# A change to a kernel

A Trainium2 kernel in raw Bass. Each change is traced through the code before it is run; then its result is given, and at the end why.

## The inputs

From the reference program:

~~~python
D_MODEL = 1024
BATCH = 1
SEQ = 512
DEPTH = 2
N_HEADS = 16
HEAD_DIM = 64
A_HEADS = 8
B_HEADS = 8
MOBA_BLOCK = 256
MOBA_TOPK = 3
MOBA_Q_CHUNK = 64
IDX_HEADS = 16
IDX_DIM = 64
DSA_TOPK_MAX = 256
DSA_Q_CHUNK = 128
DILATED_PATTERNS = ((128, 1), (512, 4), (2048, 16))
REL_BUCKETS = 32
REL_MAX_DIST = 128
D_FF = 2816
CONV_WIDTH = 3
RMS_EPS = 1e-6
DEPTH_2 = 1
CTX_LEN = 256
GRID_W = 64
BRANCH_WIDTH = 512
N_BRANCH = 3
A_KV_HEADS = 2
WINDOW = 128
B_KV_HEADS = 2
C_HEADS = 4
C_DK = 128
C_DV = 128
CHUNK = 64
BLOCK = 128
CONV_W = 3
ROPE_THETA = 10000.0
AXIS_ROPE_DIM = HEAD_DIM // 2
N_MOD = 6
EPS = 1e-6
NEG_BIG = -1e30
PROJ_SIZES = (A_HEADS * HEAD_DIM, A_KV_HEADS * HEAD_DIM, A_KV_HEADS * HEAD_DIM,
              B_HEADS * HEAD_DIM, B_KV_HEADS * HEAD_DIM, B_KV_HEADS * HEAD_DIM,
              C_HEADS * C_DK, C_HEADS * C_DK, C_HEADS * C_DK, C_HEADS * C_DV, C_HEADS * C_DV,
              N_BRANCH * D_MODEL)
PROJ_WIDTH = sum(PROJ_SIZES)
def setup_inputs(seed=0):
    out = dict(first_inputs(seed))
    for name, value in second_inputs(seed + 1).items():
        if name != "x":
            out[name + "_2"] = value
    return out
def setup_inputs(seed=0):
    import zlib
    import numpy as np
    out = dict(_drawn_inputs(seed))
    spreads = {}
    factors = {'idx_k_norm': 4.696,
     'attn_norm': 2.96,
     'final_norm': 2.809,
     'ctx_2': 4.4,
     'b_mod_2': 2.826,
     'norm_mix_2': 7.284,
     'norm_ffn_2': 9.971,
     'sink_a_2': 8.0,
     'qn_b_2': 8.0,
     'kn_b_2': 8.0,
     'gn_c_2': 8.0,
     'b_dw_2': 23.633}
    for name, (base, spread) in spreads.items():
        noise = np.random.default_rng([zlib.crc32(name.encode()), seed]).standard_normal(out[name].shape)
        drawn = base * np.exp(spread * noise) if base else spread * noise
        out[name] = jnp.asarray(drawn.astype(out[name].dtype))
    for name, factor in factors.items():
        out[name] = (out[name] * factor).astype(out[name].dtype)
    return out
~~~

## The kernel

This version passes the check below. Parts that the changes do not touch are left out, as marked.

~~~python
import math
from contextlib import ExitStack
import numpy as np
import concourse.bass as bass
from concourse import mybir
F = mybir.dt.float32
R = mybir.dt.float32r
U8 = mybir.dt.uint8
ALU = mybir.AluOpType
ACT = mybir.ActivationFunctionType
AX = mybir.AxisListType
S = 512
D = 1024
KD = 8
DFF = 2816
HALF = 11
# ... lines 17 to 38 left out
MERGE = [(2 * p + j, br) for p in range(4) for br in range(3) for j in range(2)]
EARLY = ((0, 4), (4, 5), (5, 6), (6, 7), (7, 12))
N_EARLY = 12
def gate_unit(n):
    m, br = MERGE[n]
# ... lines 44 to 68 left out
    for n, (m, br) in enumerate(MERGE):
# ... lines 70 to 83 left out
    def up(self, step, by=1):
        self.n += by
        self.value[step] = self.n
        return self.sem, by
    def at(self, step):
        return self.sem, 0 if self.counting else self.value[step]
# ... lines 90 to 97 left out
        self.do, self.seen = do, {}
    def wait_ge(self, sem, value):
        if self.seen.get(id(sem), 0) < value:
            self.do.wait_ge(sem, value)
            self.seen[id(sem)] = value
# ... lines 103 to 106 left out
def build_in(nc, t, out, ctx):
# ... lines 108 to 115 left out
    def sb(name, shape, dt=F, at=None):
        n = int(np.prod(shape[1:])) * (1 if dt == U8 else 4)
        n = (n + 63) // 64 * 64
        if at is None:
            off = top[0]
            top[0] += n
        else:
            off = at
        assert off + n <= nc.sbuf_usable_end, (name, off + n)
        return nc.alloc_sbuf_tensor_at(name, list(shape), dt, offset=off)
    psum = ctx.enter_context(nc.psum_tensor("psum", [128, 4096], F))
    ps = [psum[:, i * 1024:i * 1024 + 1024] for i in range(4)]
    bank = [psum[:, i * 512:i * 512 + 512] for i in range(8)]
# ... lines 129 to 136 left out
    XT = sb("XT", [128, KD, S])
    hH = sb("hH", [128, KD, S], R)
    hL = sb("hL", [128, KD, S], R)
    NR, NH = 3, 3
# ... lines 141 to 149 left out
    sq = [sb(f"sq{i}", [128, S]) for i in range(2)]
# ... lines 151 to 155 left out
    ssum = sb("ssum", [128, S])
    mark1 = top[0]
# ... lines 158 to 178 left out
    top[0] = mark1
    gH = sb("gH", [128, HALF, S], R)
    gL = sb("gL", [128, HALF, S], R)
# ... lines 182 to 184 left out
    cbc1 = sb("cbc1", [128, D])
    ctx_at = top[0]
    mjunk = sb("mjunk", [128, D])
    ctxT = sb("ctxT", [128, KD, CTX], at=ctx_at)
    sq_eps = sb("sq_eps", [128, S], at=ctx_at)
    top[0] = ctx_at + 8192
    cbc = [sb("cbc0", [128, D]), cbc1]
# ... lines 192 to 199 stand in the diff
    hcH = sb("hcH", [128, KD, CTX], R, at=hc_at)
    hcL = sb("hcL", [128, KD, CTX], R, at=hc_at + 8192)
    top[0] = mark1
    mixed2 = sb("mixed2", [128, 8, S])
    yc_at = top[0]
    yc = sb("yc", [128, 4, S])
    mark3 = top[0]
# ... lines 207 to 236 left out
    lfH, lfL = sb("lfH", [128, 6, 128], R), sb("lfL", [128, 6, 128], R)
# ... lines 238 to 242 left out
    Z = [in_blocks(ssum[:, :]), in_blocks(hf[1][:, :])]
    scT = in_blocks(hf[0][:, :])
    qa = [in_blocks(sq[i][:, :]) for i in range(2)]
    st8 = [sb(f"st{i}", [128, 3, 128], at=tails[3 + i]) for i in range(3)]
    f6 = sb("f6", [128, 2, 6], at=mark4 + 8192)
    f6r = sb("f6r", [128, 6], at=mark4 + 8192 + 64)
    e4f = E4[:, :, :, :].rearrange("p a b c -> p (a b c)")
# ... lines 250 to 262 stand in the diff
        return XT[:, n, :] if n < 7 else XT[:, 7, :] if n == 11 else hcG[:, n - 7, :]
    def state(d, c):
        n_ = 4 * d + c
# ... lines 266 to 280 left out
    d_rope, d_park, d_back = several("d_rope", 2), signal("d_park"), several("d_back", 4)
    w_hi, w_lo, gemm = signal("w_hi"), signal("w_lo"), signal("gemm")
    ev_a, ev_v = signal("ev_a"), signal("ev_v")
    eps_s, x_s, sq_s, ss_v, ss_p, tot = (signal(x) for x in ("eps_s", "x_s", "sq_s", "ss_v", "ss_p", "tot"))
# ... lines 285 to 296 left out
    cv_a, cv_v, sg_a, sg_p, gh_s, gl_s = (signal(x) for x in ("cv_a", "cv_v", "sg_a", "sg_p", "gh_s", "gl_s"))
# ... lines 298 to 301 left out
    hn_s, hn_mm, hn_ln, hn_rs, hn_x = (signal(x) for x in ("hn_s", "hn_mm", "hn_ln", "hn_rs", "hn_x"))
    t6_mm, t6_c = signal("t6_mm"), signal("t6_c")
    g_k, g_fa, g_fv, g_fe, g_lt, g_lh, g_ll = (signal("g_" + x) for x in ("k", "fa", "fv", "fe", "lt", "lh", "ll"))
    g_kt, g_cu, g_e, g_kd, g_dc, g_E, g_kv, g_st = (
        signal("g_" + x) for x in ("kt", "cu", "e", "kd", "dc", "E", "kv", "st"))
# ... lines 307 to 309 left out
    g_oc, g_ty, g_tz = signal("g_oc"), signal("g_ty"), signal("g_tz")
    y_h, y_lv, y_lp, m_g, m_v, m_p, m_h, m_l, fin_s = (
        signal(x) for x in ("y_h", "y_lv", "y_lp", "m_g", "m_v", "m_p", "m_h", "m_l", "fin_s"))
    units = weight_units()
    at = {u: n for n, u in enumerate(units)}
# ... lines 315 to 321 stand in the diff
            return wHx[apart[n]][:]
        if n in apart and buf is wLb:
            return wLx[apart[n]][:]
        return buf[n % 3][:, :kt * nc_]
# ... lines 326 to 334 left out
    def ac_high(ac, n):
        if n < len(units):
            ac.wait_ge(*d_raw[n % NR].at(n))
# ... lines 338 to 344 stand in the diff
            ve.wait_ge(*w_hi.at(n))
            ve.do.tensor_tensor(flat_of(wLb, n), flat_of(rawb, n), flat_of(wHb, n).bitcast(F),
                                ALU.subtract).then_inc(*w_lo.up(n))
    def pe_steps(pe, n, parts, group):
        H, L, kt = tiles_of(wHb, n), tiles_of(wLb, n), size(n)[0]
        pe.wait_ge(*low_at(n))
        for k in range(kt):
            for high, low, o, ready in parts:
                ready(k)
                pe.do.matmul(o, H[:, k, :], high(k), start=k == 0, stop=False)
                pe.do.matmul(o, H[:, k, :], low(k), start=False, stop=False)
                ins = pe.do.matmul(o, L[:, k, :], high(k), start=False, stop=k == kt - 1)
            if k == kt - 1:
                ins.then_inc(*gemm.up(n))
            if k % group == group - 1:
                yield
    def pe_unit(pe, n, *parts):
        for _ in pe_steps(pe, n, parts, size(n)[0]):
            pass
    def tiles(z):
        return lambda k: z[:, k, :]
    def norm_ready(pe, z, split):
        def ready(k):
            pe.wait_ge(*hl_v.at((z, k, 1) if z == "ffn2" else (z, k)))
        return tiles(split[0]), tiles(split[1]), ready
    def h_part(pe, z, o):
        high, low, ready = norm_ready(pe, z, (hH, hL))
        return high, low, o, ready
    def c_part(pe, o):
        high, low, ready = norm_ready(pe, "ctx", (hcH, hcL))
# ... lines 375 to 380 left out
    def add_square(lane, own, z, k, n):
# ... lines 382 to 384 left out
        lane.do.tensor_tensor(ssum[:, :n], ssum[:, :n], sq[k % 2][:, :n], ALU.add).then_inc(*own.up((z, k)))
    def pe_total(pe, z, n):
        pe.wait_ge(*(ss_v if z == "attn0" else ss_p).at((z, 5)))
        pe.do.matmul(bank[7][:, :n], C("ones"), ssum[:, :n], start=True, stop=False)
        pe.wait_ge(*sq_s.at((z, 6)))
        pe.do.matmul(bank[7][:, :n], C("ones"), sq[0][:, :n], start=False, stop=False)
        pe.wait_ge(*sq_s.at((z, 7)))
        pe.do.matmul(bank[7][:, :n], C("ones"), sq[1][:, :n], start=False, stop=True).then_inc(*tot.up(z))
    def ac_scale(ac, z, n, to=rs):
        ac.wait_ge(*tot.at(z))
        ac.wait_ge(*eps_s.at(0))
        ac.do.activation(to[:, :n], bank[7][:, :n], ACT.Ln, scale=1.0 / D,
# ... lines 397 to 403 stand in the diff
        ac.wait_ge(*ss_p.at((z, k - 2)))
        ac.do.activation(sq[k % 2][:, tokens(t)], xt(k)[:, tokens(t)], ACT.Square).then_inc(*sq_s.up((z, k, t)))
    def po_half_square(po, z, k, t):
        po.wait_ge(*sq_s.at((z, k, t)))
        po.wait_ge(*ss_p.at((z, 5) if k == 6 else (z, 6, t)))
        po.do.tensor_tensor(ssum[:, tokens(t)], ssum[:, tokens(t)], sq[k % 2][:, tokens(t)],
                            ALU.add).then_inc(*ss_p.up((z, k, t)))
    def pe_half_total(pe, z, k, t):
# ... lines 412 to 414 left out
        ins = pe.do.matmul(bank[7][:, tokens(t)], C("ones"), ssum[:, tokens(t)], start=True, stop=k == 7)
        if k == 7:
            ins.then_inc(*tot.up((z, t)))
    def pe_end_total(pe, z):
        pe.wait_ge(*sq_s.at((z, 7, 1)))
        pe.do.matmul(bank[7][:, tokens(1)], C("ones"), sq[1][:, tokens(1)], start=False, stop=True).then_inc(*tot.up((z, 1)))
    def ac_half_scale(ac, z, t):
        ac.wait_ge(*tot.at((z, t)))
        ac.wait_ge(*eps_s.at(0))
        ac.do.activation(rs[:, tokens(t)], bank[7][:, tokens(t)], ACT.Ln, scale=1.0 / D,
# ... lines 425 to 431 stand in the diff
                if t == 0:
                    pe.wait_ge(*low_at(n))
                    pe.wait_ge(*x_s.at((key, m - 3)))
# ... lines 435 to 441 stand in the diff
                for k in range(last + 1):
                    pe_tile(pe, n, part, k, t == 1 and k == last, half_a.up((key, m)) if t == 0 and k == last else None)
                    if (t, m, k) == (1, 6, 5):
                        pe_half_total(pe, z, 7, 0)
                    elif (t, m, k) == (1, 7, 9):
                        pe_half_total(pe, z, 6, 1)
    def ve_half_tile(ve, key, n, m, t, scale):
        ve.wait_ge(*(gemm.at(n) if t else half_a.at((key, m))))
        ve.wait_ge(*x_before(key, m))
        x_ = xt(m)[:, tokens(t)]
        ve.do.scalar_tensor_tensor(x_, bank[tile_banks[m, t]][:, tokens(t)], scale, x_, ALU.mult,
                                   ALU.add).then_inc(*x_s.up((key, m) if t else (key, m, 0)))
# ... lines 454 to 462 left out
    def ve_half_low(ve, k, t):
        ve.wait_ge(*hh_s.at(("ffn2", k, t)))
        ve.do.scalar_tensor_tensor(hL[:, k, tokens(t)], hf[k % 2][:, tokens(t)], shift_f(k),
                                   hH[:, k, tokens(t)].bitcast(F), ALU.add, ALU.subtract).then_inc(*hl_v.up(("ffn2", k, t)))
    def ac_gain(ac, z, k):
        ac.do.activation(hH[:, k, :], xt(k), ACT.Identity, scale=M(z, k, k + 1)).then_inc(*hh_s.up((z, k)))
    def ve_gain(ve, z, k):
        ve.wait_ge(*hh_s.at((z, k)))
        ve.do.scalar_tensor_tensor(hL[:, k, :], xt(k), M(z, k, k + 1), hH[:, k, :].bitcast(F), ALU.mult,
                                   ALU.subtract).then_inc(*hl_v.up((z, k)))
# ... lines 473 to 558 left out
        return next(x for x in fill[layer] if x.kind == kind and x.c == p)
# ... lines 560 to 567 left out
    def layer_order(a):
        if a.layer == 1:
            out_ = [("ticks", 24)]
            per = [(3, 3)] * 28 + [(2, 2)] * 6 + [(0, 0)]
            last = 8 + 32
        else:
            out_ = [("ticks", 80)]
# ... lines 575 to 582 left out
    def follow(a, ticks, steps, index=None, keep=None):
        for what, n in layer_order(a):
# ... lines 585 to 597 left out
    def pe_fill(pe, layer):
# ... lines 599 to 603 left out
        def mixed(half):
            def ready(k):
                pe.wait_ge(*at_low.at((attn[layer].key, 4 * half + k)))
            return lambda k: mixH[:, 4 * half + k, :], lambda k: mixL[:, 4 * half + k, :], ready
        for x in fill[layer]:
# ... lines 609 to 612 left out
            if x.kind == "wo":
                high, low, ready = mixed(x.half)
# ... lines 615 to 823 left out
    def wide_parts(s, u):
        g, _, i = wide_at(s)
# ... lines 826 to 914 left out
    def ac_wide(ac):
        for s in range(wide_n + 2):
# ... lines 917 to 934 left out
            if s >= 2 and (s - 2) % 4 == 3:
                q = s - 2
                g, c, _ = wide_at(q)
# ... lines 938 to 981 left out
        for n, _ in enumerate(steps):
# ... lines 983 to 1125 left out
    def po_masked(po, a):
        steps = [s for s in range(32) if is_masked(a, s)]
# ... lines 1128 to 1159 left out
    def po_squares(po, z, m, n=S):
# ... lines 1161 to 1217 left out
    def pe_ffn(pe, layer):
        up, down, z = f"up{layer}", f"dn{layer}", normed[layer]
# ... lines 1220 to 1223 left out
        for half in range(2):
            for j in range(HALF):
                n = half * HALF + j
                for what, u, b in (("v", n, j % 2), ("g", 22 + n, 2 + j % 2)):
# ... lines 1228 to 1234 left out
                    elif layer == 2:
                        pe.wait_ge(*x_s.at(("wout", 7)))
                    elif what == "v":
                        pe.wait_ge(*at_m.at((attn[layer].key, 31, 1)))
                    else:
                        pe.wait_ge(*x_s.at(((f"wo{layer}", 1), 7)))
# ... lines 1241 to 1243 left out
            def ready(k, half=half):
                pe.wait_ge(*gl_s.at((layer, half, k)))
            for m in range(8):
                if layer == 2 and half == 1 and m >= 6:
                    continue
                if m >= 3:
                    pe.wait_ge(*x_s.at(((down, half), m - 3)))
                elif half == 1:
                    pe.wait_ge(*x_s.at(((down, 0), (6, 7, 5)[m])))
                else:
                    pe.wait_ge(*(x_s.at(("wout", (6, 7, 5)[m])) if layer == 2 else at_low.at((attn[layer].key, 7))))
                steps = pe_steps(pe, at[down, half * 8 + m], [(tiles(gH), tiles(gL), bank[4 + m % 3], ready)], 1)
                if m == 0:
                    first = steps
                if m < 2:
                    for _ in range(HALF - 1):
                        next(steps)
                if layer == 1 and half == 1 and m == 7:
                    for _ in range(HALF - 2):
                        next(steps)
                    pe_end_sums(pe)
                if m:
                    for x in (first, steps) if m == 1 else (steps,):
                        for _ in x:
                            pass
                if layer == 1 and half == 0 and m == 4:
# ... lines 1270 to 1277 stand in the diff
        pe.wait_ge(*ss_p.at(("end1", 5)))
        pe.do.matmul(bank[7], C("ones"), ssum[:], start=True, stop=False)
        pe.wait_ge(*sq_s.at(("end1", 6)))
        pe.do.matmul(bank[7], C("ones"), sq[0][:], start=False, stop=False)
        pe.wait_ge(*x_s.at((("dn1", 1), 5)))
        pe.wait_ge(*sgv.at("eps"))
        pe.do.matmul(bank[6], C("ones"), ssum_g[:], start=True, stop=False)
    def pe_last_sums(pe):
        pe.wait_ge(*sg2.at(7))
        pe.do.matmul(bank[6], C("ones"), hf[0][:], start=False, stop=False)
        pe.wait_ge(*sg2.at("eps"))
# ... lines 1289 to 1297 stand in the diff
                    lambda k: pe.wait_ge(*hl_v.at(("ffn2", k, t))))
        for n, _ in ns:
            pe.wait_ge(*low_at(n))
        for k in range(KD):
            for n, b in ns:
# ... lines 1303 to 1309 stand in the diff
                    pe_tile(pe, n, part(b, 1), k, k == KD - 1)
    def ac_ffn(ac, layer):
        up, down, z = f"up{layer}", f"dn{layer}", normed[layer]
# ... lines 1313 to 1316 left out
        else:
            ac_half_scale(ac, z, 0)
            ac.wait_ge(*x_s.at(("wout", 6)))
            ac_half_square(ac, z, 6, 1)
            for k in range(KD):
                ac_half_high(ac, k, 0)
                if k == 2:
                    ac.wait_ge(*x_s.at(("wout", 7)))
                    ac_half_square(ac, z, 7, 1)
            ac_half_scale(ac, z, 1)
            for k in range(KD):
                ac_half_high(ac, k, 1)
        j0 = (TAPS2 if layer == 2 else TAPS1)[0][1]
        for half in range(2):
            for j in range(HALF):
# ... lines 1332 to 1338 stand in the diff
                        ac.wait_ge(*gemm.at(at[up, u]))
                    m = n - 2 if j >= 2 else (10, 9)[j] if half else None
                    if m is not None:
# ... lines 1342 to 1347 left out
                ac.wait_ge(*cv_v.at((layer, n, "g")))
                if m is not None:
                    ac.wait_ge(*gl_s.at((layer, m // HALF, m % HALF)))
                ac.do.activation(sg[q][:], cg_[q][:], ACT.Silu).then_inc(*sg_a.up((layer, n)))
                ac.wait_ge(*sg_p.at((layer, n)))
                if half == 1:
                    ac.wait_ge(*gemm.at(at[down, 7]))
                ac.do.activation(gH[:, j, :], sg[q][:], ACT.Copy).then_inc(*gh_s.up((layer, n)))
# ... lines 1356 to 1366 left out
            for m in range(8):
                if layer == 2 and half == 1 and m >= 6:
                    ac.wait_ge(*x_s.at(((down, 1), m, 0)))
# ... lines 1370 to 1375 left out
                if half == 1:
# ... lines 1377 to 1393 left out
                    if layer == 0:
                        ac.wait_ge(*gemm.at(at["up0", 43]))
# ... lines 1396 to 1405 left out
    def ve_ffn(ve, layer, scale=None):
        up, down, z = f"up{layer}", f"dn{layer}", normed[layer]
# ... lines 1408 to 1412 left out
        else:
            ve.wait_ge(*m_p.at((7, 2)))
            for t in range(2):
# ... lines 1416 to 1422 left out
                ve_half_low(ve, KD - 1, t)
        for half in range(2):
            for j in range(HALF):
                n = half * HALF + j
                q = j % 2
                for what, u, b, dst in (("v", n, q, cv), ("g", 22 + n, 2 + q, cg_)):
                    d, of_ = dst[q], bank[b]
                    if layer < 2:
                        of_ = scaled[what]
                        ve.wait_ge(*gemm.at(at[up, u]))
# ... lines 1433 to 1439 stand in the diff
                        to, of = (d[:, off:], of_[:, :S - off]) if off > 0 else (d[:, :S + off], of_[:, -off:])
                        if i:
                            ve.wait_ge(*cv_v.at((layer, n, what, 0)))
                        ve.do.scalar_tensor_tensor(to, of, w_, to, ALU.mult, ALU.add).then_inc(
                            *cv_v.up((layer, n, what) if i else (layer, n, what, 0)))
                if layer < 2:
                    ve_mods(ve, layer, mod_units(layer, half, j))
            for m in range(8):
                n = at[down, half * 8 + m]
                if layer == 2 and half == 1 and m >= 6:
                    ve_half_tile(ve, (down, 1), n, m, 0, scale(m))
# ... lines 1451 to 1455 left out
                else:
                    ve.wait_ge(*gemm.at(n))
                    ve.wait_ge(*x_before((down, half), m))
                    ve.do.scalar_tensor_tensor(xt(m), bank[4 + m % 3], scale(m), xt(m), ALU.mult,
                                               ALU.add).then_inc(*x_s.up(((down, half), m)))
                if not (layer == 1 and half == 1 and m == 7):
                    ve_low(ve, n + 3)
                if half == 1 and layer == 1 and 0 < m < 7:
# ... lines 1464 to 1466 left out
                    ve.do.tensor_tensor(ssum_g[:], ssum_g[:], hf[0][:], ALU.add).then_inc(*sgv.up(m))
# ... lines 1468 to 1471 left out
                if half == 1 and layer == 1 and m == 6:
                    ve.wait_ge(*sgv.at(6))
                    ve.wait_ge(*ss_p.at(("end1", 5)))
                    ve.do.scalar_tensor_tensor(ssum_g[:], ssum[:], EPS, ssum_g[:], ALU.mult, ALU.add).then_inc(*sgv.up("sum"))
# ... lines 1476 to 1519 left out
    def sp_ffn(sp, layer):
        up, down = f"up{layer}", f"dn{layer}"
# ... lines 1522 to 1607 left out
    def ac_head_square(ac, key):
        src, _, _, squares, _, _ = head_rows(key)
        ac.do.activation(squares, src, ACT.Square).then_inc(*hn_s.up(key))
    def pe_head_sum(pe, key):
        _, _, _, squares, _, b = head_rows(key)
        pe.wait_ge(*hn_s.at(key))
        pe.do.matmul(b, C("blk"), squares, start=True, stop=True).then_inc(*hn_mm.up(key))
    def ac_head_log(ac, key):
        _, _, _, _, factor, b = head_rows(key)
        ac.wait_ge(*hn_mm.at(key))
        ac.do.activation(factor, b, ACT.Ln, scale=1.0 / 64, bias=eps_t[:, 0:1]).then_inc(*hn_ln.up(key))
# ... lines 1619 to 1621 left out
        ac.do.activation(factor, factor, ACT.Exp, scale=-0.5).then_inc(*hn_rs.up(key))
    def ve_head(ve, key):
        src, _, gain, _, factor, _ = head_rows(key)
# ... lines 1625 to 1627 left out
    def pe_tile(pe, n, part, k, last=False, tell=None):
        high, low, o, ready = part
        H, L, kt = tiles_of(wHb, n), tiles_of(wLb, n), size(n)[0]
# ... lines 1631 to 1646 left out
    def pe_block2(pe):
        ns = [unit2(*x) for x in front2]
# ... lines 1649 to 1657 left out
        for slot in range(KD + 4):
# ... lines 1659 to 1663 left out
        for k, _ in enumerate(pe_steps(pe, unit2("v", 1, 0), [h_part(pe, "mix2", bank[0]), c_part(pe, bank[1][:, :CTX])], 1)):
# ... lines 1665 to 1674 left out
        for k, _ in enumerate(pe_steps(pe, unit2("q", 0, 0), [h_part(pe, "mix2", bank[6])], 1)):
# ... lines 1676 to 1679 left out
        for k, _ in enumerate(pe_steps(pe, unit2("q", 0, 1), [h_part(pe, "mix2", bank[0])], 1)):
# ... lines 1681 to 1684 left out
        for k, _ in enumerate(pe_steps(pe, unit2("q", 0, 2), [h_part(pe, "mix2", bank[2])], 1)):
# ... lines 1686 to 1690 left out
        for k, _ in enumerate(pe_steps(pe, unit2("q", 0, 3), [h_part(pe, "mix2", bank[1])], 1)):
# ... lines 1692 to 1694 left out
    def ac_evict2(ac, kind, g, c):
# ... lines 1696 to 1700 left out
        to = vtmp[g][:, 0:S] if kind == "v" else ktmp[g]
# ... lines 1702 to 1710 left out
        ac.do.activation(qtmp[c], bank[b], ACT.Copy, scale=(-0.125, 1.0)[g]).then_inc(*ev_a.up(n))
# ... lines 1712 to 1747 left out
        ve.do.tensor_tensor(sc1[:, 48:56], gm, M("final"), ALU.mult).then_inc(*bl.up("gmf"))
# ... lines 1749 to 1788 left out
            ve.do.scalar_tensor_tensor(xt(k), xt(k), M("final", k, k + 1), rs[:], ALU.mult,
                                       ALU.mult).then_inc(*x_s.up(("fin1", k)))
    def po_block2(po):
        ffn1_done(po)
        for key in ropes2:
# ... lines 1794 to 1825 left out
    def ac_queries(ac):
        for c in range(4):
            for i in range(4):
                if i == 3:
# ... lines 1830 to 1832 left out
                    ac.wait_ge(*hn_mm.at(query_before(("q", 1, c))))
# ... lines 1834 to 1868 left out
    def g_order():
        out_ = [("ticks", 0, 6), ("fb", 0, 0), ("ticks", 0, 99)]
# ... lines 1871 to 1895 stand in the diff
        f, v, q, b, s = [(at["win", n + h], x) for n, x in ((16, "f"), (24, "v"), (12, "q"), (20, "b"), (28, "s"))]
        return [f, v, b, q, s] if h else [q, f, v, b, s]
# ... lines 1898 to 1906 left out
        return ev_a.at(n if what in "qsg" else (n, "ctx"))
    def pe_heads(pe, h):
# ... lines 1909 to 1911 left out
        for n, what in fill_units(h):
# ... lines 1913 to 1916 left out
            elif what == "f" and h >= 2:
                pe.wait_ge(*hn_ln.at(("t", h - 2)))
# ... lines 1919 to 1930 left out
        for n, what in fill_units(h):
# ... lines 1932 to 1963 left out
        for n, what in fill_units(h):
# ... lines 1965 to 1970 left out
    def ticks(gens, make, lane, h, n):
        if h not in gens:
            gens[h] = make(lane, h)
        for _ in range(n):
# ... lines 1975 to 1979 left out
    def pe_tail(pe, h):
        pe.wait_ge(*hn_s.at(("t", h)))
        pe.wait_ge(*g_cp.at((h, 1, 7)))
        pe.do.matmul(tail_bank(h), C("ones"), sq[0][:], start=True, stop=True).then_inc(*hn_mm.up(("t", h)))
    def ac_tail_square(ac, h):
        ac.wait_ge(*g_o.at(h))
        ac.do.activation(sq[0][:], bank[2], ACT.Square).then_inc(*hn_s.up(("t", h)))
# ... lines 1987 to 1991 left out
    def ac_tail(ac, h):
        ac.wait_ge(*hn_mm.at(("t", h)))
        if h:
            ac.wait_ge(*g_tz.at(h - 1))
        ac.do.activation(rs[:], tail_bank(h), ACT.Ln, scale=1.0 / 128, bias=eps_t[:, 0:1]).then_inc(*hn_ln.up(("t", h)))
        ac.wait_ge(*hn_ln.at(("t", h)))
        ac.do.activation(rs[:], rs[:], ACT.Exp, scale=-0.5).then_inc(*hn_rs.up(("t", h)))
    def ve_tail(ve, h):
        ve.wait_ge(*hn_rs.at(("t", h)))
        if h < 3:
            ve.do.tensor_tensor(rs[:], XT[:, 7, :], rs[:], ALU.mult).then_inc(*g_ty.up(h))
        else:
            ve.do.scalar_tensor_tensor(rs[:], bank[2], M("gn"), rs[:], ALU.mult, ALU.mult).then_inc(*g_ty.up(h))
    def po_tail(po, h):
        po.wait_ge(*g_ty.at(h))
        po.wait_ge(*ev_a.at(at["win", 28 + h]))
        po.do.tensor_tensor(yc[:, h, :], yc[:, h, :], rs[:], ALU.mult).then_inc(*g_tz.up(h))
    def ac_split(ac, c):
        ac.do.activation(yH(c), branch(c), ACT.Copy).then_inc(*y_h.up(c))
    def ve_split(ve, c):
        ve.wait_ge(*y_h.at(c))
        ve.do.tensor_tensor(yL[:, c, :], branch(c), yH(c).bitcast(F), ALU.subtract).then_inc(*y_lv.up(c))
# ... lines 2014 to 2131 left out
    def ac_recurrence(ac, gens):
        g_begin(ac)
        for x in order_g:
            what, h, d = x[0], x[1], x[2] if len(x) > 2 else None
            if what == "ticks":
# ... lines 2137 to 2148 stand in the diff
                    ac_sigmoid(ac, n)
            elif what == "fb":
                ac.wait_ge(*g_fv.at((h, d, 1)))
# ... lines 2152 to 2160 left out
            elif what == "lf":
                ac.wait_ge(*g_lt.at((h, d)))
                ac.do.activation(lfH[:, 0:4, :], b3(bank[4], 4), ACT.Copy).then_inc(*g_lh.up((h, d, 0)))
                ac.do.activation(lfH[:, 4:6, :], b3(bank[5][:, :CTX], 2), ACT.Copy).then_inc(*g_lh.up((h, d, 1)))
# ... lines 2165 to 2173 left out
            elif what == "decay":
                grp = x[3]
                for c in range(4):
                    ac.wait_ge(*g_dc.at((h, d, grp, c)))
# ... lines 2178 to 2208 left out
    def ve_recurrence(ve, gens):
        g_begin(ve)
        scored = None
        for x in order_g:
            what, h, d = x[0], x[1], x[2] if len(x) > 2 else None
            if what == "ticks":
                ticks(gens, ve_heads, ve, h, d)
            elif what == "fb":
                if (h, d) == (0, 0):
# ... lines 2218 to 2224 stand in the diff
                ve.do.tensor_tensor(lfL[:, 0:4, :], b3(bank[4], 4), lfH[:, 0:4, :].bitcast(F),
                                    ALU.subtract).then_inc(*g_ll.up((h, d, 0)))
                ve.wait_ge(*g_lh.at((h, d, 1)))
                ve.do.tensor_tensor(lfL[:, 4:6, :], b3(bank[5][:, :CTX], 2), lfH[:, 4:6, :].bitcast(F),
                                    ALU.subtract).then_inc(*g_ll.up((h, d, 1)))
            elif what == "v6":
# ... lines 2231 to 2237 stand in the diff
            elif what == "kt":
                ve.wait_ge(*g_kt.at((h, d)))
                ve.wait_ge(*g_e.at((h, d, 0)))
# ... lines 2241 to 2244 left out
            elif what == "state":
                first, second = ((4, 5), (5, 4))[d]
                s0 = (0, 3)[d]
                if x[3] == 0:
# ... lines 2249 to 2254 left out
                    ve.do.scalar_tensor_tensor(state(d, s0), state(d, s0), f6[:, d, second:second + 1], b128(3, second - 4),
                                               ALU.mult, ALU.add).then_inc(*g_st.up((h, d, 1)))
                    continue
                for i, c in enumerate(((0, 1, 2), (3, 2, 1))[d]):
                    to = c + (1, -1)[d]
                    ve.wait_ge(*g_st.at((h, d, 1 + i)))
                    ve.do.scalar_tensor_tensor(state(d, to), state(d, c), f6[:, d, c:c + 1], b128(2, c),
                                               ALU.mult, ALU.add).then_inc(*g_st.up((h, d, 2 + i)))
# ... lines 2263 to 2267 left out
            elif what == "qa":
                ve.wait_ge(*g_E.at((h, d, 0, 3)))
                ve.wait_ge(*ev_a.at(at["win", 12 + h]))
                if h:
                    ve.wait_ge(*g_o.at(h - 1))
                    ve.wait_ge(*hn_mm.at(("t", h - 1)))
# ... lines 2274 to 2290 left out
    def po_recurrence(po):
        g_begin(po)
        for x in order_g:
# ... lines 2294 to 2296 left out
            elif what == "zp":
# ... lines 2298 to 2300 left out
                po.do.tensor_tensor(Z[0], in_blocks(kcc[0][:, 0:S]), in_blocks(kcc[1][:, 0:S]), ALU.add).then_inc(*g_zi.up(h))
# ... lines 2302 to 2309 left out
    def sp_recurrence(sp):
        g_begin(sp)
        sp.do.dma_start(e4f, t["decay"].rearrange("p a b -> p (a b)")).then_inc(*d_dec.up(0, 16))
        sp.wait_ge(*bl.at("dec"))
        sp.do.dma_start(lmf, t["lmask"]).then_inc(*d_lm.up(0, 16))
        for n, _ in fill_units(0)[-3:]:
# ... lines 2316 to 2319 left out
    def pe_merge(pe):
        for n, (m, br) in enumerate(MERGE):
            z = n % 2
            def ready(k, br=br):
                pe.wait_ge(*y_lv.at(4 * br + k))
            if n >= N_EARLY:
                pe.wait_ge(*m_g.at(MERGE[n - 2]))
# ... lines 2327 to 2329 left out
            if n >= 2:
                pe.wait_ge(*m_v.at(MERGE[n - 2]))
            else:
# ... lines 2333 to 2353 stand in the diff
                ac.wait_ge(*g_tz.at(3))
                ac_split(ac, 11)
            if n >= N_EARLY:
                ac_high(ac, at[gate_unit(n)] + 3)
                ac.wait_ge(*gemm.at(at[gate_unit(n)]))
                if n >= N_EARLY + 2:
                    ac.wait_ge(*m_v.at(MERGE[n - 2]))
                ac.do.activation(gt[z][:], bank[z], ACT.Sigmoid).then_inc(*m_g.up((m, br)))
# ... lines 2362 to 2370 stand in the diff
            ac.wait_ge(*x_s.at(("wout", m)))
            if m == 0:
                ac.wait_ge(*m_v.at((7, 2)))
            ac_square(ac, "ffn2", m, xt(m))
        for m in (6, 7):
# ... lines 2376 to 2388 stand in the diff
                ve_low(ve, at[gate_unit(n)] + 3)
            ve_low(ve, at["wbr", 8 * br + m] + 3)
# ... lines 2391 to 2407 stand in the diff
            ve.wait_ge(*x_before("wout", m))
            ve.do.scalar_tensor_tensor(xt(m), bank[4 + m % 3], modT[:, 16 + m, 0:1], xt(m), ALU.mult,
                                       ALU.add).then_inc(*x_s.up(("wout", m)))
            ve_low(ve, n + 3)
        ve_wout_half(ve, 6, 0)
# ... lines 2413 to 2436 stand in the diff
            for m in (6, 7):
                po_half_square(po, "ffn2", m, t)
    def sp_merge(sp):
        for n, (m, br) in enumerate(MERGE):
# ... lines 2441 to 2451 stand in the diff
    def tensor_program(pe):
        follow(E0, pe_fill(pe, 0), pe_pairs(pe, E0), lambda n: pe_index(pe, n))
        pe_ffn(pe, 0)
# ... lines 2455 to 2458 left out
        beside(pe_wide(pe), lambda: ticks(gens, pe_heads, pe, 0, 1))
# ... lines 2460 to 2462 left out
    def scalar_program(ac):
# ... lines 2464 to 2477 left out
        for m in (6, 7):
            ac.wait_ge(*x_s.at((("dn2", 1), m)))
# ... lines 2480 to 2525 left out
        for n, _ in fill_units(0)[:-3]:
# ... lines 2527 to 2544 left out
    def _(e):
        sync_program(Lane(e))
    @blk.tensor
    def _(e):
        tensor_program(Lane(e))
    @blk.vector
    def _(e):
        vector_program(Lane(e))
    @blk.scalar
    def _(e):
        scalar_program(Lane(e))
    @blk.gpsimd
    def _(e):
# ... lines 2558 to 2579 left out
        up = tt_ >= mid
# ... lines 2581 to 2611 left out
def pack(w, kt=None):
# ... lines 2613 to 2665 left out
def kernel(**inputs):
# ... lines 2667 to 2672 left out
    t["park"] = nc.dram_tensor("park", (128, KD, S), F, kind="Internal").ap()
# ... lines 2674 to 2679 left out
~~~

## The check

Each version is built for the chip and then run in the instruction-level simulator with its race detector on. The run must end, and the outputs must be finite and agree with the reference within bounds. A version can fail by a data race, a semaphore race, a deadlock, NaN or inf, wrong values, a read of memory that it has not written, or a refusal by the build. The simulator fills memory that was never written with NaN and refuses most reads of bytes that still belong to an earlier tile.

## Change 1, to the kernel above

~~~diff
--- before.py
+++ after.py
@@ -192,8 +192,8 @@
     mbuf = [sb(f"mbuf{i}", [128, D]) for i in range(4)]
     rc = sb("rc", [128, CTX])
     hx = [sb(f"hx{i}", [128, CTX]) for i in range(2)]
-    wHx, wLx = [[sb(f"w{x}x{i}", [128, D], R, at=mark1 + HALF * S * 4 + 6144 + 4096 * (2 * i + (x == "L")))
-                 for i in range(2)] for x in "HL"]
+    wHx, wLx = [[sb(f"w{x}x{i}", [128, D], R, at=mark1 + (HALF * S * 4, 0)[i == 2] + 6144 + 4096 * (2 * (i % 2) + (x == "L")))
+                 for i in range(3)] for x in "HL"]
     ssum_g = hf[1]
     scaled = {"v": hf[0], "g": hf[1]}
     hc_at = mark1 + 2 * HALF * S * 4
@@ -250,13 +250,14 @@
     lmf = e4f[:, 0:15 * 128].rearrange("p (m n) -> p m n", m=15)
     yHs = [sb(f"yH{i}", [128, 4, S], R, at=x) for i, x in enumerate((hc_at, mark3, mark4))]
     yL = sb("yL", [128, 12, S], R, at=mark1)
-    acc = [ssum, sb("acc1", [128, S], at=mark3 + 8192)]
+    acc1 = sb("acc1", [128, S], at=mark3 + 8192)
     assert mark3 + 8192 + 2048 <= mark4
     hcG = sb("hcG", [128, 4, S], at=hc_at + 8192)
     top[0] = hc_at + 16384
     mH = sb("mH", [128, KD, S], R)
     mLs = [sb(f"mL{k}", [128, S], R) for k in range(7)] + [sb("mL7", [128, S], R, at=hc_at + 8192)]
     gt, tmp = sq, hf
+    accs = [ssum[:], acc1[:], XT[:, 0, :], XT[:, 1, :], ssum[:], acc1[:], hcG[:, 1, :], hcG[:, 2, :]]
     def yH(c):
         return yHs[c // 4][:, c % 4, :]
     def gate_at(n):
@@ -315,7 +316,12 @@
     def size(n):
         name = units[n][0]
         return KTS[name], (16 if name == "wi" else 128)
-    apart = {at["up2", 22]: 0, at["up2", 1]: 1}
+    apart = {at["up2", 22]: 0, at["up2", 1]: 1, at["up2", 23]: 2}
+    def unit_before(n):
+        n -= NH
+        while n in apart:
+            n -= NH
+        return n
     def flat_of(buf, n):
         kt, nc_ = size(n)
         if n in apart and buf is wHb:
@@ -338,7 +344,7 @@
             if n in apart:
                 ac.wait_ge(*gemm.at(at["wout", 0]))
             elif n >= NH:
-                ac.wait_ge(*gemm.at(n - NH))
+                ac.wait_ge(*gemm.at(unit_before(n)))
             ac.do.activation(flat_of(wHb, n), flat_of(rawb, n), ACT.Copy).then_inc(*w_hi.up(n))
     def ve_low(ve, n):
         if n < len(units):
@@ -397,7 +403,7 @@
                          bias=eps_t[:, 0:1]).then_inc(*rs_ln.up(z))
         ac.wait_ge(*rs_ln.at(z))
         ac.do.activation(to[:, :n], to[:, :n], ACT.Exp, scale=-0.5).then_inc(*rs_s.up(z))
-    tile_banks = {(6, 0): 4, (7, 0): 5, (6, 1): 6, (7, 1): 3}
+    tile_banks = {(6, 0): 4, (7, 0): 5, (6, 1): 6, (7, 1): 4}
     def tokens(t):
         return slice(256 * t, 256 * t + 256)
     def ac_half_square(ac, z, k, t):
@@ -425,7 +431,7 @@
                          bias=eps_t[:, 0:1]).then_inc(*rs_ln.up((z, t)))
         ac.wait_ge(*rs_ln.at((z, t)))
         ac.do.activation(rs[:, tokens(t)], rs[:, tokens(t)], ACT.Exp, scale=-0.5).then_inc(*rs_s.up((z, t)))
-    def pe_last_tiles(pe, z, key, ns, high, low, ready, free):
+    def pe_last_tiles(pe, z, key, ns, high, low, ready):
         for t in range(2):
             for m in (6, 7):
                 n = ns[m - 6]
@@ -435,7 +441,7 @@
                 elif m == 6:
                     pe.wait_ge(*x_s.at((key, 5)))
                 else:
-                    free()
+                    pe.wait_ge(*x_s.at((key, 6, 0)))
                 part = (lambda k, t=t: high(k)[:, tokens(t)], lambda k, t=t: low(k)[:, tokens(t)],
                         bank[tile_banks[m, t]][:, tokens(t)], ready)
                 last = size(n)[0] - 1
@@ -1270,8 +1276,7 @@
                     pe.wait_ge(*rs_ln.at("ffn1"))
                     pe_total(pe, "ctx", CTX)
         if layer == 2:
-            pe_last_tiles(pe, "final", (down, 1), (at[down, 14], at[down, 15]), tiles(gH), tiles(gL), ready,
-                          lambda: pe.wait_ge(*cv_v.at((2, 20, "g"))))
+            pe_last_tiles(pe, "final", (down, 1), (at[down, 14], at[down, 15]), tiles(gH), tiles(gL), ready)
             pe_end_total(pe, "final")
     def pe_end_sums(pe):
         pe.wait_ge(*rs_ln.at("ctx"))
@@ -1289,9 +1294,11 @@
         pe.do.matmul(bank[6], C("ones"), sq_eps[:], start=False, stop=True).then_inc(*rr_mm.up(0))
         pe.wait_ge(*sq_s.at(("end1", 7)))
         pe.do.matmul(bank[7], C("ones"), sq[1][:], start=False, stop=True).then_inc(*tot.up("end1"))
-    first_units = {(0, "v"): 0, (0, "g"): 2, (1, "v"): 1}
+    first_units = {(0, "v"): 0, (0, "g"): 2, (1, "v"): 1, (1, "g"): 3}
     def pe_first_units(pe):
         pe.wait_ge(*m_v.at((7, 2)))
+        pe.wait_ge(*g_ty.at(3))
+        pe.wait_ge(*hn_ln.at(("t", 3)))
         ns = [(at["up2", n if what == "v" else 22 + n], b) for (n, what), b in first_units.items()]
         def part(b, t):
             return (lambda k: hH[:, k, tokens(t)], lambda k: hL[:, k, tokens(t)], bank[b][:, tokens(t)],
@@ -1303,7 +1310,7 @@
                 pe_tile(pe, n, part(b, 0), k)
             if k == 2:
                 pe_half_total(pe, "ffn2", 7, 1)
-        for slot in range(KD + 4):
+        for slot in range(KD + 2 * len(ns) - 2):
             for i, (n, b) in enumerate(ns):
                 if 0 <= slot - 2 * i < KD:
                     k = slot - 2 * i
@@ -1332,7 +1339,8 @@
                 n = half * HALF + j
                 q = j % 2
                 for what, u, b, dst in (("v", n, q, cv), ("g", 22 + n, 2 + q, cg_)):
-                    ac_high(ac, at[up, u] + 3)
+                    if at[up, u] + 3 not in apart:
+                        ac_high(ac, at[up, u] + 3)
                     if layer < 2:
                         ac.wait_ge(*up_s.at((layer, n, what)))
                     else:
@@ -1433,7 +1441,8 @@
                         if n:
                             ve.wait_ge(*cv_v.at((layer, n - 1, what)))
                         ve.do.tensor_tensor(of_[:], bank[b], rs[:], ALU.mult).then_inc(*up_s.up((layer, n, what)))
-                    ve_low(ve, at[up, u] + 3)
+                    if at[up, u] + 3 not in apart:
+                        ve_low(ve, at[up, u] + 3)
                     ve.wait_ge(*cv_a.at((layer, n, what)))
                     for i, (off, tap) in enumerate(taps):
                         w_ = M(cw, tap * 44 + u, tap * 44 + u + 1)
@@ -1871,25 +1880,32 @@
         for h in range(4):
             for d in range(2):
                 nxt = turn_after(h, d)
-                out_ += [("lf", h, d), ("zp", h, d) if d else ("v6", h, d), ("ticks", h + 1, 2 if d else 3)]
+                out_ += [("lf", h, d), ("zp", h, d) if d else ("v6", h, d)]
+                out_ += [("yh", 4 * d), ("yh", 4 * d + 1), ("yh", 4 * d + 2), ("yl", 4 * d)] if h == 3 else []
+                out_ += [("ticks", h + 1, 2 if d else 3)]
                 out_ += [("tsum", h - 1)] if h and d == 0 else []
-                out_ += [("kt", h, d), ("ticks", h + 1, 2), ("decay", h, d, 0), ("kv", h, d), ("make", h, d, 1),
+                out_ += [("kt", h, d)]
+                out_ += [("yl", 4 * d + 1), ("yl", 4 * d + 2)] if h == 3 else []
+                out_ += [("ticks", h + 1, 2), ("decay", h, d, 0), ("kv", h, d), ("make", h, d, 1),
                          ("state", h, d, 0)]
                 out_ += [("ticks", h + 1, 1), ("zi", h, d), ("ticks", h + 1, 1)] if d else [("ticks", h + 1, 2)]
                 out_ += [("state", h, d, 1), ("make", h, d, 2), ("qa", h, d), ("make", h, d, 3), ("use", h, d, 1)]
+                out_ += [("yh", 4 * d + 3)] if h == 3 else []
                 out_ += [("tail", h - 1)] if h and d == 0 else []
                 out_ += [("ticks", h + 1, 2 if d else 1), ("use", h, d, 2), ("decay", h, d, 1)]
                 out_ += [("yc", h - 1)] if h and d == 0 else []
                 out_ += [("fa", *nxt)] if nxt else [("sigmoids", h, d)]
-                out_ += [("ticks", h + 1, 2), ("make", h, d, 4), ("make", h, d, 5), ("use", h, d, 3), ("ticks", h + 1, 2),
-                         ("make", h, d, 6), ("use", h, d, 4)]
+                out_ += [("ticks", h + 1, 2), ("make", h, d, 4), ("make", h, d, 5), ("use", h, d, 3)]
+                out_ += [("yl", 4 * d + 3)] if h == 3 else []
+                out_ += [("ticks", h + 1, 2), ("make", h, d, 6), ("use", h, d, 4)]
                 out_ += [("fv", *nxt)] if nxt else []
-                out_ += [("split", 4 * d, 0), ("split", 4 * d + 1, 0)] if h == 3 else []
                 out_ += [("ticks", h + 1, 1), ("make", h, d, 7), ("use", h, d, 5), ("ticks", h + 1, 1), ("use", h, d, 6)]
                 out_ += [("fb", *nxt)] if nxt else []
-                out_ += [("split", 4 * d + 2, 0), ("split", 4 * d + 3, 0)] if h == 3 else []
                 out_ += [("ticks", h + 1, 2), ("use", h, d, 7)]
-            out_ += [("ticks", h + 1, 4), ("out", h)] + ([("o", h)] if h < 3 else []) + [("ticks", h + 1, 99)]
+            out_ += [(x, c) for c in (8, 9, 10) for x in ("yh", "yl")] if h == 3 else []
+            out_ += [("ticks", h + 1, 4), ("out", h), ("o", h)]
+            out_ += [("ticks", h + 1, 2), ("tsum", h), ("tail", h), ("yc", h)] if h == 3 else []
+            out_ += [("ticks", h + 1, 99)]
         return out_
     order_g = g_order()
     def g_units(h):
@@ -2137,12 +2153,15 @@
                 ticks(gens, ac_heads, ac, h, d)
             elif what == "fa":
                 ac_forget(ac, h, d)
-            elif what == "split":
+            elif what == "yh":
                 if h < 4:
                     ac.wait_ge(*gemm.at(at["win", 23]))
-                else:
+                elif h < 8:
                     ac.wait_ge(*g_fv.at((3, 1, 2)))
                     ac.wait_ge(*t6_mm.at(("h", 3)))
+                else:
+                    ac.wait_ge(*g_dc.at((3, 1, 1, 3)))
+                    ac.wait_ge(*g_tz.at(h - 8))
                 ac_split(ac, h)
             elif what == "sigmoids":
                 for n in range(7):
@@ -2218,7 +2237,7 @@
                     ve_masks(ve)
             elif what == "fv":
                 ve_forget(ve, h, d)
-            elif what == "split":
+            elif what == "yl":
                 ve_split(ve, h)
             elif what == "lf":
                 ve.wait_ge(*g_lh.at((h, d, 0)))
@@ -2231,7 +2250,7 @@
                 if h:
                     ve.wait_ge(*g_o.at(h - 1))
                 ve_turn6(ve, ("h", h), [vr[:, 0:3, :], vr[:, 3:6, :]], 6, 7)
-            elif what == "o":
+            elif what == "o" and h < 3:
                 ve_output(ve, h)
             elif what == "yc":
                 ve_tail(ve, h)
@@ -2333,21 +2352,25 @@
                 pe.wait_ge(*g_E.at((3, 1, 1, 3)))
             pe_unit(pe, at["wbr", 8 * br + m], (lambda k, br=br: yH(4 * br + k),
                                                 lambda k, br=br: yL[:, 4 * br + k, :], bank[6 + z], ready))
-            if n == 0:
-                pe_tail(pe, 3)
-        for m in range(6):
+        steps = [pe_steps(pe, at["wout", m], [(tiles(mH), lambda k: mLs[k][:], bank[4 + m], lambda k: pe.wait_ge(*m_l.at(k)))], 1)
+                 for m in range(2)]
+        for one in steps:
+            for _ in range(KD - 1):
+                next(one)
+        for one in steps:
+            next(one)
+        for m in range(2, 6):
             if m >= 3:
                 pe.wait_ge(*x_s.at(("wout", m - 3)))
             elif m == 2:
                 pe.wait_ge(*m_v.at((6, 2)))
             pe_unit(pe, at["wout", m], (tiles(mH), lambda k: mLs[k][:], bank[4 + m % 3], lambda k: pe.wait_ge(*m_l.at(k))))
         pe_last_tiles(pe, "ffn2", "wout", (at["wout", 6], at["wout", 7]), tiles(mH), lambda k: mLs[k][:],
-                      lambda k: pe.wait_ge(*m_l.at(k)), lambda: pe.wait_ge(*hn_ln.at(("t", 3))))
+                      lambda k: pe.wait_ge(*m_l.at(k)))
+    def ac_merged(ac, m):
+        ac.wait_ge(*m_p.at((m, 2)))
+        ac.do.activation(mH[:, m, :], accs[m], ACT.Copy).then_inc(*m_h.up(m))
     def ac_merge(ac):
-        ac_tail_square(ac, 3)
-        for c in range(8, 11):
-            ac_split(ac, c)
-        ac_tail(ac, 3)
         for n, (m, br) in enumerate(MERGE):
             z = n % 2
             if n == 2:
@@ -2362,9 +2385,10 @@
             elif n >= 7:
                 ac_sigmoid(ac, n)
             ac_high(ac, at["wbr", 8 * br + m] + 3)
-            if br == 2:
-                ac.wait_ge(*m_p.at((m, 2)))
-                ac.do.activation(mH[:, m, :], acc[m % 2][:], ACT.Copy).then_inc(*m_h.up(m))
+            if n >= 2 and MERGE[n - 2][1] == 2:
+                ac_merged(ac, MERGE[n - 2][0])
+        ac_merged(ac, 6)
+        ac_merged(ac, 7)
         ac.do.preload_act_table_set("natural_log")
         for m in range(6):
             ac_high(ac, at["wout", m] + 3)
@@ -2376,13 +2400,11 @@
             ac_high(ac, at["wout", m] + 3)
             ac.wait_ge(*x_s.at(("wout", m, 0)))
             ac_half_square(ac, "ffn2", m, 0)
+        ac_high(ac, at["up2", 23])
     def ve_merge(ve):
         ve.wait_ge(*g_o.at(3))
-        for c in range(8, 11):
-            ve_split(ve, c)
-        ve_tail(ve, 3)
         for n, (m, br) in enumerate(MERGE):
-            z, j = n % 2, m % 2
+            z = n % 2
             if n == 3:
                 ve_split(ve, 11)
             if n >= N_EARLY:
@@ -2391,17 +2413,17 @@
             ve.wait_ge(*gemm.at(at["wbr", 8 * br + m]))
             ve.wait_ge(*m_g.at((m, br)))
             if br == 0:
-                if m >= 2:
-                    ve.wait_ge(*m_h.at(m - 2))
-                    ve.wait_ge(*m_l.at(m - 2))
-                to = acc[j]
+                if m in (4, 5):
+                    ve.wait_ge(*m_h.at(m - 4))
+                    ve.wait_ge(*m_l.at(m - 4))
+                to = accs[m]
             else:
                 users = [x for i, x in enumerate(MERGE) if i < n and i % 2 == z and x[1]]
                 if users:
                     ve.wait_ge(*m_p.at(users[-1]))
-                to = tmp[z]
+                to = tmp[z][:]
             gate = gate_at(n) if n < N_EARLY else gt[z][:]
-            ve.do.tensor_tensor(to[:], bank[6 + z], gate, ALU.mult).then_inc(*m_v.up((m, br)))
+            ve.do.tensor_tensor(to, bank[6 + z], gate, ALU.mult).then_inc(*m_v.up((m, br)))
         for m in range(6):
             n = at["wout", m]
             ve.wait_ge(*gemm.at(n))
@@ -2413,24 +2435,23 @@
         ve_low(ve, at["wout", 6] + 3)
         ve_wout_half(ve, 7, 0)
         ve_low(ve, at["wout", 7] + 3)
+        ve_low(ve, at["up2", 23])
         ve_wout_half(ve, 6, 1)
     def ve_wout_half(ve, m, t):
         ve_half_tile(ve, "wout", at["wout", m], m, t, modT[:, 16 + m, 0:1])
     def po_merge(po):
-        po_tail(po, 3)
         for n, (m, br) in enumerate(MERGE):
-            j = m % 2
             if br:
                 po.wait_ge(*m_v.at((m, br)))
                 if br == 2:
                     po.wait_ge(*m_p.at((m, 1)))
-                po.do.tensor_tensor(acc[j][:], acc[j][:], tmp[n % 2][:], ALU.add).then_inc(*m_p.up((m, br)))
+                po.do.tensor_tensor(accs[m], accs[m], tmp[n % 2][:], ALU.add).then_inc(*m_p.up((m, br)))
             if br == 2:
                 po.wait_ge(*m_h.at(m))
                 po.wait_ge(*m_p.at((m, 2)))
                 if m == 7:
                     po.wait_ge(*m_v.at(MERGE[7]))
-                po.do.tensor_tensor(mLs[m][:], acc[j][:], mH[:, m, :].bitcast(F), ALU.subtract).then_inc(*m_l.up(m))
+                po.do.tensor_tensor(mLs[m][:], accs[m], mH[:, m, :].bitcast(F), ALU.subtract).then_inc(*m_l.up(m))
         for m in range(6):
             po_squares(po, "ffn2", m)
         for t in range(2):
@@ -2441,11 +2462,14 @@
             if n >= N_EARLY:
                 sp_raw(sp, at[gate_unit(n)] + 6)
             sp_raw(sp, at["wbr", 8 * br + m] + 6)
-            if n >= 10 and n % 2 == 0 and n < 18:
-                i = (n - 10) // 2
+            if n in (10, 12, 14):
+                i = (n - 8) // 2
                 sp.wait_ge(*m_v.at(MERGE[2 * i]))
                 sp.wait_ge(*m_v.at(MERGE[2 * i + 1 if i < 3 else 11]))
                 sp.do.dma_start(XT[:, 2 * i:2 * i + 2, :], t["park"][:, 2 * i:2 * i + 2, :]).then_inc(*d_back[i].up(0, 16))
+            elif n == 18:
+                sp.wait_ge(*m_l.at(3))
+                sp.do.dma_start(XT[:, 0:2, :], t["park"][:, 0:2, :]).then_inc(*d_back[0].up(0, 16))
         sp_units(sp, "wout", 0, 8)
     def shift_f(k):
         return modT[:, 24 + k, 0:1]
~~~

### Trace

1. The diff, in order.
- `wHx`/`wLx` gain index 2, at mark1+6144 and mark1+10240, 4096 bytes each.
- `acc` becomes `acc1` and the eight-entry `accs` (ssum, acc1, XT0, XT1, ssum, acc1, hcG1, hcG2).
- `apart` gains up2 23, and `unit_before` sets the ring wait.
- `tile_banks[7,1]` goes from 3 to 4, and `free` becomes a wait on `x_s((key,6,0))`.
- `pe_first_units` takes (1,"g") in bank 3, with two new waits and a longer slot loop.
- FFN `ac_high`/`ve_low` skip apart units.
- `g_order` splits into "yh"/"yl", and head 3's o/tsum/tail/yc move into the recurrence.
- `pe_merge` interleaves wout 0 and 1; `ac_merged` lags by two trips; the third apart unit is prepared at the end of the merge; the XT reloads are reordered.

2. Third apart buffer. The bytes are mark1+6144..14336, which are gH rows 3 to 6 and yL rows 3 to 6. Can the write hit yL still being read? `ac.wait_ge(*gemm.at(at["wout", 0]))` follows every wbr matmul in PE order, and the Trainium skill (TensorE) says matmuls complete in program order. The write is safe. Does gH row 3 overwrite it early? That write follows the gate of n=3, whose gemm comes after up2 23's on PE. Closed.

3. Ring. Call up2 0 unit U. Assuming the v/g order of the consumers, U+1, U+2, U+3 are 22, 1, 23; the body of `weight_units` is left out. `unit_before(U+4)`: U+1 is apart, so U-2 = wout 6, the last user of that slot. U+5 gives U-1 and U+6 gives U. Each is the true earlier slot user.

4. Missing or duplicate preparation? wout 5, 6, 7 plus 3 prepare U, U+1, U+2. U+3 is prepared by `ac_high(ac, at["up2", 23])` and `ve_low(ve, at["up2", 23])`. The FFN trip j=0 "v" would prepare U+3 again and is skipped; j=0 "g" prepares U+4. Each is made once. SP's body is left out, but the visible +6 calls issue U+3 in wout 5's turn.
AC reaches `ac_high(U+3)` after `x_s(wout,7,0)`. VE reaches its low after that half and before (6,1). AC needs nothing from (6,1) first, so no cycle.

5. Bank 4 for (7,1). Before it, (6,0) wrote bank 4 tokens 0..255. A start on tokens 256..511 clears the bank's bits, not its data. `pe.wait_ge(*x_s.at((key, 6, 0)))` shows the (6,0) group closed and VE's read finished, so there is neither a collision nor a lost sum. The VE increment needs only `half_a`, raised earlier. VE reads through `tile_banks`, so it follows the move. Both wout and dn2 call sites drop `free`.

6. First units. Banks 0, 2, 1, 3. Slots run to 8+8-2=14, so i=3 sees k 0..7 at slots 6..13. Complete. Bank 2 is last read by `ve_tail(3)`, covered by `g_ty.at(3)`; bank 3's old `free` wait, `hn_ln.at(("t", 3))`, is now here. Token half 0 ends for all units before half 1 starts, so bits cleared by the second start lose nothing. The skip in `pe_ffn` is in left-out lines.

7. Accumulators. MERGE n = 6p+2br+j.
- m=2 starts at n=6 in XT0, and gate 0 was consumed by VE at n=0. m=3 at n=7 uses XT1, gate 1 consumed at n=1.
- m=4 at n=12 reuses ssum after `m_h.at(0)` and `m_l.at(0)`; m=5 likewise for acc1.
- m=6 at n=18 uses hcG1, which was gate 8, consumed at n=8; m=7 at n=19 uses hcG2, gate 9.
- mL7 is on hcG0 only, so it does not touch accs[7].
- wLx[0] covers acc1's bytes, but wout 0's gemm needs `m_l(7)`, after the m=5 readers.

8. Deadlock from the lag? `ac_merged(0)` is at AC n=6, after a wait for wbr 2's gemm, which needs `m_v` of n=4. VE n=4 needs `m_p` of n=2. PO at n=4 blocks on `m_h(0)`, after issuing `m_p((0,2))`. VE n=9 needs `m_p` of n=5, behind that block; AC n=6 does not need VE n=9. Middle: `ac_merged(2)` at n=12 needs m_v of n=10; VE n=15 needs m_p of n=11, which waits for m_h(2). Late: VE n=21 needs m_p of n=17, behind m_h(4) at AC n=18, which needs only m_v of n=16. The last two come after the loop, and wout 2's weights need only wbr 23's gemm. No cycle.

9. wout interleave. Each generator yields per k; seven `next` calls give k=0..6, the eighth gives k=7 and the gemm increment, wout 0 first. Banks 4 and 5 are separate. The low weights of wout 0 and 1 come from AC/VE trips 22 and 23, which do not wait on wout. Closed.

10. XT reload. n=10, 12, 14 load pairs 1, 2, 3 with the gate waits; pair 3 waits for MERGE[11]. Pair 0 at n=18 waits `m_l.at(3)`: PO has read accs[3], and since PO waited for `m_h`, AC has too. SP has by then issued beyond what AC n=13 needs. Each pair keeps its own semaphore.

11. Early splits. "yh" counts rise in c order 0..11, as do the VE ones. c<4 needs hcH free: unit 23 is the last context unit in `g_units(3)` = f,v,b,q,s. yL[c] is mixed2[c] or yc[c-8] in place, after yH(c) is made.
For c=8..10, yH covers mark4..mark4+6144. The wait `g_dc((3,1,1,3))` is after the last decay product, and `g_tz(h - 8)` guards yc. What sits at mark4 is left out.

12. c=4..7 now come before "kt"(3,1), c=4..6 right after "zp". Does mark3..mark3+8192 hold something that kt reads? The layout is in left-out lines. The printed waits, `g_fv((3,1,2))` and `t6_mm(("h",3))`, name the forget and value-transpose readers; AC has also passed `g_lt((3,1))`. No printed line shows another reader. This stays the weakest point.

13. Head 3 tail. "o" is now emitted for h=3, and VE's copy is guarded by `h < 3`. AC's handler is left out; the removed direct `ac_tail_square(ac, 3)` fits one on "o". The lanes share the order out, o, two ticks, tsum, tail, yc. PE waits `hn_s`, AC waits `hn_mm`, VE `hn_rs`, PO `g_ty`; each producer stands earlier. The result enters c=11 after AC's `g_tz.at(3)` at n=2.
Do gates 7..11 still in the ticks share `tail_bank(3)`? The old `free` wait points to bank 3, while later gates use bank 0 or 1. The early gates' banks are left out, and nothing printed conflicts.

14. Weighing. No fault follows from the printed lines. The riskiest new access is yH(4..6) at mark3 before kt(3,1), closed as far as printed by `t6_mm.at(("h", 3))` and `g_fv.at((3, 1, 2))`; next is the tail sum among gate ticks. If either fails, it would be a data race. The forecast is a pass.

Verdict before the run: it passes the check (chance of passing: 73 in 100).

### Result

The version passed the check. It also gave the right result on a Trainium2 chip.

## Why change 1 passed

A near version deadlocked:

~~~text
DeadlockException: Deadlock detected!
simulate(): machine quiescent with 7 timeline(s) still parked — deadlock:
  Core 0: PL waits for ACT, ACT waits for PL.
  Core 0: PL is stuck at I-22281 (EventSemaphore, just before kernel.py:2458): m_h (Sem242) is 2 and must be >= 3. ACT I-21125 (Activation, kernel.py:2372) would add 1, but comes 3 instructions after I-21120, where ACT is stuck; 5 more instructions would add to it.
  Core 0: ACT is stuck at I-21120 (Activation, kernel.py:2386): m_l (Sem243) is 2 and must be >= 3. PL I-22282 (TensorTensor, kernel.py:2458) would add 1, but comes 1 instruction after I-22281, where PL is stuck; 5 more instructions would add to it.
[cut]
~~~

From that version to this one:

~~~diff
--- before.py
+++ after.py
@@ -258,5 +258,5 @@
     mLs = [sb(f"mL{k}", [128, S], R) for k in range(7)] + [sb("mL7", [128, S], R, at=hc_at + 8192)]
     gt, tmp = sq, hf
-    accs = [ssum[:], acc1[:], sq[0][:], sq[1][:], ssum[:], acc1[:], hcG[:, 1, :], hcG[:, 2, :]]
+    accs = [ssum[:], acc1[:], XT[:, 0, :], XT[:, 1, :], ssum[:], acc1[:], hcG[:, 1, :], hcG[:, 2, :]]
     def yH(c):
         return yHs[c // 4][:, c % 4, :]
@@ -2382,6 +2382,4 @@
                 if n >= N_EARLY + 2:
                     ac.wait_ge(*m_v.at(MERGE[n - 2]))
-                else:
-                    ac.wait_ge(*m_l.at(2 + z))
                 ac.do.activation(gt[z][:], bank[z], ACT.Sigmoid).then_inc(*m_g.up((m, br)))
             elif n >= 7:
@@ -2416,7 +2414,5 @@
             ve.wait_ge(*m_g.at((m, br)))
             if br == 0:
-                if m == 2:
-                    ve.wait_ge(*hn_mm.at(("t", 3)))
-                elif m in (4, 5):
+                if m in (4, 5):
                     ve.wait_ge(*m_h.at(m - 4))
                     ve.wait_ge(*m_l.at(m - 4))
@@ -2467,9 +2463,12 @@
                 sp_raw(sp, at[gate_unit(n)] + 6)
             sp_raw(sp, at["wbr", 8 * br + m] + 6)
-            if n >= 10 and n % 2 == 0 and n < 18:
-                i = (n - 10) // 2
+            if n in (10, 12, 14):
+                i = (n - 8) // 2
                 sp.wait_ge(*m_v.at(MERGE[2 * i]))
                 sp.wait_ge(*m_v.at(MERGE[2 * i + 1 if i < 3 else 11]))
                 sp.do.dma_start(XT[:, 2 * i:2 * i + 2, :], t["park"][:, 2 * i:2 * i + 2, :]).then_inc(*d_back[i].up(0, 16))
+            elif n == 18:
+                sp.wait_ge(*m_l.at(3))
+                sp.do.dma_start(XT[:, 0:2, :], t["park"][:, 0:2, :]).then_inc(*d_back[0].up(0, 16))
         sp_units(sp, "wout", 0, 8)
     def shift_f(k):
~~~

The delayed `ac_merged` is where this could most easily have broken. Pool at trip 10 waits `m_h.at(2)` (count 3), which the Scalar engine raises only at the end of trip 12, after that trip's gate Sigmoid. That Sigmoid must therefore not need `m_l(2)`.

The near version kept `accs[2]` in `sq[0]`, which is also `gt[0]`, so the Sigmoid had to take `ac.wait_ge(*m_l.at(2 + z))`. The message shows the resulting cycle. ACT I-21120 is stuck on `m_l` 2 of 3. Pool's I-22281 is stuck on `m_h` 2 of 3. The Activation that would raise `m_h`, I-21125, comes 3 instructions after I-21120.

Here `accs[2]` and `accs[3]` are `XT[:, 0, :]` and `XT[:, 1, :]`. Gates 0 and 1 were in those rows, and the Vector engine consumed them at n=0 and 1, before it writes the rows at n=6 and 7. The Sigmoids of trips 12 and 13 do not write there, so the wait is gone.

The cost is a later reload of pair 0: `elif n == 18` with `sp.wait_ge(*m_l.at(3))` runs after both accumulators are read. Without that wait no printed line orders the reload after the last reads of those sums (not run). The deciding rule comes from the code: an in-order engine must not wait on a count that depends on its own later instruction.

The trace in hindsight. Step 8 decided it: trip 12 reaches `ac_merged(2)` needing only `m_v` of n=10. Steps 7 and 10 closed the XT rows and their reload.

Step 5 is false in "The VE increment needs only `half_a`": `ve_half_tile` also waits `x_before(key, m)`. Step 12 is false in "c=4..7 now come before "kt"(3,1)": only 4, 5 and 6 do, while 7 follows `("use", h, d, 1)`.

Steps 4, 6, 11, 12 and 13 rested partly on left-out lines: SP's +6 in `sp_units`, the skip in `pe_ffn`, the bytes at mark4 and mark3, the "o" handler, and the early gates' banks. The pass reports no fault at any of these doubts in the simulator, and the chip run gave the right result.

To carry over. When an instruction that frees a buffer is moved later in an engine's program, check each earlier wait on that engine for a count that needs it through another engine. If the buffer is moved instead, check that its reload waits for the last reader.
